# A change to a kernel

A Trainium2 kernel in Tile. Each change is traced through the code before it is run; then its result is given, and at the end why.

## The inputs

From the reference program:

~~~python
D_MODEL = 1024
BATCH = 1
SEQ = 512
DEPTH = 2
D_FF = 2816
N_SUB = 3
W_A = D_MODEL // 2
W_B = D_MODEL // 2
H_A = 8
DH_A = W_A // H_A
G_B = 8
DG_B = W_B // G_B
CONV_A = 4
CONV_B = 31
LRU_C = 8.0
W_C = D_MODEL
H_C = 8
DH_C = W_C // H_C
CHUNK = 128
EPS = 1e-6
kernel_name = "hybrid_rglru_conformer_gmlp_block"
_first_inputs = setup_inputs
_narrow_inputs = setup_inputs
~~~

The reference program's inputs, by name, type and shape:

~~~text
x: float32 [1, 512, 1024]
c: float32 [1, 1024]
ada_w: float32 [2, 1024, 9216]
ada_b: float32 [2, 9216]
norm_pre: float32 [2, 3, 1024]
norm_post: float32 [2, 3, 1024]
ffn_w13: float32 [2, 2, 1024, 5632]
ffn_w2: float32 [2, 2, 2816, 1024]
ab_w_in: float32 [1, 1024, 2048]
a_conv_w: float32 [1, 4, 512]
a_conv_b: float32 [1, 512]
a_gate_w: float32 [1, 8, 64, 128]
a_gate_b: float32 [1, 8, 128]
a_lam: float32 [1, 512]
b_conv_w: float32 [1, 31, 512]
b_conv_b: float32 [1, 512]
b_norm_g: float32 [1, 512]
b_norm_b: float32 [1, 512]
ab_w_out: float32 [1, 1024, 1024]
c_w_in: float32 [1, 1024, 2048]
c_b_in: float32 [1, 2048]
c_norm_g: float32 [1, 1024]
c_norm_b: float32 [1, 1024]
c_w_s: float32 [1, 8, 128, 128]
c_b_s: float32 [1, 8, 128]
c_w_out: float32 [1, 1024, 1024]
~~~

## The kernel

This version passes the check below.

~~~python
from contextlib import ExitStack
import concourse.bass as bass
import concourse.tile as tile
from concourse import mybir
from concourse._compat import with_exitstack
F32 = mybir.dt.float32
F32R = mybir.dt.float32r
I32 = mybir.dt.int32
AF = mybir.ActivationFunctionType
ALU = mybir.AluOpType
ADD, SUB, MUL, MAX, MIN = ALU.add, ALU.subtract, ALU.mult, ALU.max, ALU.min
P = 128
D = 1024
T = 512
KT = D // P
DFF = 2816
CHUNKS = ((0, 7), (7, 14), (14, 22))
NPAIR = 22
EPS = 1e-6
NTAIL = 6
AT1 = (0, 1, 5)
AT2 = (0, 2, 6)
HALVES = ((0, 256), (256, 512))
_VEC = [
    ("ada_b", 144), ("pre", 48), ("post", 48), ("acw", 16), ("acb", 4), ("lam", 4), ("gbr", 4), ("gbi", 4),
    ("bcw", 124), ("bcb", 4), ("bng", 4), ("bnb", 4), ("cbu", 8), ("cng", 8), ("cnb", 8),
]
_OFF = {}
_n = 0
for _name, _w in _VEC:
    _OFF[_name] = (_n, _w)
    _n += _w
NVEC = _n
@with_exitstack
def trunk_kernel(ctx: ExitStack, tc: tile.TileContext, a: dict, out: bass.AP):
    nc = tc.nc
    V, S, PE, G = nc.vector, nc.scalar, nc.tensor, nc.gpsimd
    ctx.enter_context(tc.manual_schedule(engines={nc.tensor.engine}))
    cst = ctx.enter_context(tc.tile_pool(name="cst", bufs=1))
    sb = ctx.enter_context(tc.tile_pool(name="sb", bufs=1))
    ps = ctx.enter_context(tc.tile_pool(name="ps", bufs=1, space=bass.MemoryType.PSUM))
    uid = [0]
    def nm(base):
        uid[0] += 1
        return f"{base}_{uid[0]}"
    def t_tmp(w=T):
        return sb.tile([P, w], F32, tag="tmp", bufs=7, name=nm("tmp"))
    def t_small(w):
        return sb.tile([P, w], F32, tag=f"small{w}", bufs=4, name=nm("sm"))
    def t_hid(dt=F32):
        return sb.tile([P, T], dt, tag="hid", bufs=17, name=nm("hid"))
    def t_y():
        return sb.tile([P, T], F32, tag="y", bufs=8, name=nm("y"))
    def t_raw():
        return sb.tile([P, 1024], F32, tag="raw", bufs=4, name=nm("raw"))
    def t_mm(shape=(P, T)):
        return ps.tile(list(shape), F32, tag="mm", bufs=6, name=nm("mm"))
    def t_st():
        return ps.tile([P, T], F32, tag="st", bufs=2, name=nm("st"))
    cb = cst.tile([P, D], F32, name="cb")
    nc.sync.dma_start(cb, a["c"].partition_broadcast(P))
    vec = cst.tile([P, NVEC], F32, name="vec")
    nc.sync.dma_start(vec, a["vec"])
    def vc(name, i=0, w=None):
        o, n = _OFF[name]
        return vec[:, o + i : o + i + (n - i if w is None else w)]
    ones = cst.tile([P, P], F32, name="ones")
    V.memset(ones, 1.0)
    ident = cst.tile([P, P], F32, name="ident")
    G.affine_select(
        out=ident, in_=ones, pattern=[[-1, P]], compare_op=ALU.is_equal, fill=0.0, base=0, channel_multiplier=1
    )
    th0 = t_raw()
    S.activation(th0, cb, AF.Tanh, scale=0.5)
    V.scalar_tensor_tensor(cb, th0, 1.0, cb, op0=ADD, op1=MUL)
    V.tensor_scalar(cb, cb, 0.5, None, op0=MUL)
    modc = cst.tile([P, 144], F32, name="modc")
    drv = cst.tile([P, 144], F32, name="drv")
    def dcol(ph, typ, f, w=1):
        o = ph * 24 + typ * 8 + f
        return drv[:, o : o + w]
    def ada_block(ph, typ, f):
        i = ph * 24 + typ * 8 + f
        w = t_raw()
        nc.sync.dma_start(w, a["ada_w"][i])
        V.scalar_tensor_tensor(w, w, 1.0, cb, op0=MUL, op1=MUL, accum_out=modc[:, i : i + 1])
    def ada_fin(ph, typ, f, w):
        i = ph * 24 + typ * 8 + f
        m = modc[:, i : i + w]
        d = dcol(ph, typ, f, w)
        n = ph * 8 + f
        if typ == 0:
            V.tensor_tensor(d, m, vc("ada_b", i, w), op=ADD)
            return
        V.tensor_tensor(m, m, vc("ada_b", i, w), op=ADD)
        V.scalar_tensor_tensor(d, m, 1.0, vc("pre" if typ == 1 else "post", n, w), op0=ADD, op1=MUL)
        if typ == 2 and ph % 3 != 1:
            V.tensor_scalar(d, d, 0.5, None, op0=MUL)
    def ada_jobs(ph, typs):
        jobs = []
        for typ in typs:
            for f in range(KT):
                def job(typ=typ, f=f):
                    ada_block(ph, typ, f)
                    if f == KT - 1:
                        ada_fin(ph, typ, 0, KT)
                jobs.append(job)
        return jobs
    bg = []
    def run_bg(n=1):
        for _ in range(n):
            if bg:
                bg.pop(0)()
    def load_w(src, cols):
        raw = t_raw()
        nc.sync.dma_start(raw[:, :cols], src)
        wh = sb.tile([P, 1024], F32R, tag="wh", bufs=8, name=nm("wh"))
        wl = sb.tile([P, 1024], F32R, tag="wl", bufs=8, name=nm("wl"))
        S.activation(wh[:, :cols], raw[:, :cols], AF.Copy)
        V.tensor_tensor(wl[:, :cols], raw[:, :cols], wh[:, :cols].bitcast(F32), op=SUB)
        return wh, wl
    def split(hi, lo, src, scale=None):
        if scale is None:
            S.activation(hi, src, AF.Copy)
            V.tensor_tensor(lo, src, hi.bitcast(F32), op=SUB)
        else:
            S.activation(hi, src, AF.Copy, scale=scale)
            V.scalar_tensor_tensor(lo, src, scale, hi.bitcast(F32), op0=MUL, op1=SUB)
    def mm3(o, w, c0, hi, lo, start, stop, shared=False):
        wh, wl = w[0][:, c0 : c0 + P], w[1][:, c0 : c0 + P]
        PE.matmul(o, lhsT=wl, rhs=hi, start=start, stop=False, skip_group_check=shared)
        PE.matmul(o, lhsT=wh, rhs=hi, start=False, stop=False, skip_group_check=shared)
        PE.matmul(o, lhsT=wh, rhs=lo, start=False, stop=stop, skip_group_check=shared)
    def rsqrt(y, v):
        w = v.shape[1]
        V.tensor_single_scalar(y.bitcast(I32), v.bitcast(I32), 1, op=ALU.logical_shift_right)
        V.tensor_scalar(y.bitcast(I32), y.bitcast(I32), -1.0, float(0x5F3759DF), op0=MUL, op1=ADD)
        V.tensor_scalar(v, v, -0.5, None, op0=MUL)
        q = t_small(w)
        for _ in range(3):
            V.tensor_tensor(q, y, y, op=MUL)
            V.tensor_tensor(q, q, v, op=MUL)
            V.scalar_tensor_tensor(y, q, 1.5, y, op0=ADD, op1=MUL)
    def rms_stat(acc, w):
        n = w // P
        st = t_st()
        for i in range(n):
            PE.matmul(st[:, i : i + 1], lhsT=acc[:, i * P : (i + 1) * P], rhs=ones[:, 0:1], start=True, stop=True)
        v = t_small(n)
        V.tensor_scalar(v, st[:, :n], 1.0 / D, EPS, op0=MUL, op1=ADD)
        y = t_small(n)
        rsqrt(y, v)
        return y
    def rms_bcast(y):
        n = y.shape[1]
        bc = t_st()
        for i in range(n):
            PE.matmul(
                bc[:, i * P : (i + 1) * P], lhsT=y[:, i : i + 1].to_broadcast([P, P]), rhs=ident, start=True, stop=True
            )
        return bc[:, : n * P]
    xs = [cst.tile([P, T], F32, name=f"x{f}") for f in range(KT)]
    hh = [cst.tile([P, T], F32R, name=f"hh{f}") for f in range(KT)]
    hl = [cst.tile([P, T], F32R, name=f"hl{f}") for f in range(KT)]
    for f in range(KT):
        nc.sync.dma_start(xs[f], a["x"][f])
    class SumSq:
        def __init__(self, w):
            self.w = w
            self.acc = None
        def add(self, src):
            if self.acc is None:
                self.acc = sb.tile([P, self.w], F32, tag="acc", bufs=2, name=nm("acc"))
                S.activation(self.acc, src, AF.Square)
                return
            t = t_tmp(self.w)
            S.activation(t, src, AF.Square)
            V.tensor_tensor(self.acc, self.acc, t, op=ADD)
    def pre_h(ph, f, bc, lo, hi):
        t = t_tmp(hi - lo)
        V.scalar_tensor_tensor(t, xs[f][:, lo:hi], dcol(ph, 1, f), bc, op0=MUL, op1=MUL)
        S.activation(hh[f][:, lo:hi], t, AF.Identity, bias=dcol(ph, 0, f))
        V.scalar_tensor_tensor(
            hl[f][:, lo:hi], t, dcol(ph, 0, f), hh[f][:, lo:hi].bitcast(F32), op0=ADD, op1=SUB
        )
    def chain(ph, ys, ssq, lo, hi, last):
        y = rms_stat(ssq.acc, hi - lo)
        yield
        bc = rms_bcast(y)
        sq = SumSq(hi - lo)
        for f in range(KT):
            t = t_tmp(hi - lo)
            V.scalar_tensor_tensor(t, ys[f][:, lo:hi], dcol(ph, 2, f), bc, op0=MUL, op1=MUL)
            V.tensor_tensor(xs[f][:, lo:hi], xs[f][:, lo:hi], t, op=ADD)
            if last:
                nc.sync.dma_start(out[f * P : (f + 1) * P, lo:hi], xs[f][:, lo:hi])
            else:
                sq.add(xs[f][:, lo:hi])
        if last:
            return
        yield
        y = rms_stat(sq.acc, hi - lo)
        yield
        bc = rms_bcast(y)
        for f in range(KT):
            pre_h(ph + 1, f, bc, lo, hi)
    def weave(steps, gen, at):
        for n, step in enumerate(steps):
            step()
            for _ in range(at.count(n)):
                next(gen, None)
        for _ in gen:
            pass
    class PairHead:
        def __init__(self, src, evac):
            self.src, self.evac_pair = src, evac
            self.w = {}
            self.banks = {}
        def units(self, ks):
            for k in ks:
                self.w[k] = load_w(self.src[k], 768)
        def alloc(self, lo, hi):
            if hi - lo == T:
                prs = [(t_mm(), t_mm()) for _ in range(3)]
                self.banks[lo] = [(g[:, :], u[:, :]) for g, u in prs]
                return False
            prs = [t_mm((P, 2, 256)) for _ in range(3)]
            self.banks[lo] = [(t[:, 0, :], t[:, 1, :]) for t in prs]
            return True
        def mm_k(self, k, lo, hi, shared):
            for p in range(3):
                for s in range(2):
                    mm3(
                        self.banks[lo][p][s], self.w[k], (2 * p + s) * P, hh[k][:, lo:hi], hl[k][:, lo:hi],
                        start=(k == 0 and not (shared and s == 1)), stop=(k == KT - 1), shared=shared,
                    )
        def mm(self, lo, hi):
            shared = self.alloc(lo, hi)
            return [lambda k=k: self.mm_k(k, lo, hi, shared) for k in range(KT)]
        def evac(self, lo, hi):
            for p in range(3):
                self.evac_pair(p, *self.banks[lo][p], lo, hi)
    class FFN:
        def __init__(self, ph, n):
            self.ph = ph
            self.r, self.w2 = a[f"w13r{n}"], [a[f"w2{c}{n}"] for c in range(3)]
            self.hid = {}
            self.head = PairHead(a[f"w13h{n}"], self.evac)
        def evac(self, j, g, u, lo, hi):
            if j not in self.hid:
                self.hid[j] = (t_hid(F32R), t_hid(F32R))
            h, l = self.hid[j]
            t = t_tmp(hi - lo)
            S.activation(t, g, AF.Tanh, scale=0.5)
            V.scalar_tensor_tensor(t, t, 1.0, g, op0=ADD, op1=MUL)
            V.scalar_tensor_tensor(t, t, 0.5, u, op0=MUL, op1=MUL)
            split(h[:, lo:hi], l[:, lo:hi], t)
        def pair(self, j):
            wg = load_w(self.r[2 * (j - 3)], 1024)
            g = t_mm()
            for k in range(KT):
                mm3(g, wg, k * P, hh[k], hl[k], k == 0, k == KT - 1)
            run_bg()
            wu = load_w(self.r[2 * (j - 3) + 1], 1024)
            u = t_mm()
            for k in range(KT):
                mm3(u, wu, k * P, hh[k], hl[k], k == 0, k == KT - 1)
            self.evac(j, g, u, 0, T)
        def down(self, c, f, w, lo, hi):
            j0, j1 = CHUNKS[c]
            o = t_mm((P, hi - lo))
            for j in range(j0, j1):
                h, l = self.hid[j]
                mm3(o, w, (j - j0) * P, h[:, lo:hi], l[:, lo:hi], j == j0, j == j1 - 1)
            if c == 0:
                S.activation(self.ys[f][:, lo:hi], o, AF.Copy)
            else:
                V.tensor_tensor(self.ys[f][:, lo:hi], self.ys[f][:, lo:hi], o, op=ADD)
        def w2_unit(self, c, f):
            j0, j1 = CHUNKS[c]
            return load_w(self.w2[c][f], (j1 - j0) * P)
        def rest(self):
            self.ys = [t_y() for _ in range(KT)]
            self.ssq = [SumSq(256) for _ in range(2)]
            for c, (j0, j1) in enumerate(CHUNKS):
                for j in range(max(j0, 3), j1):
                    self.pair(j)
                for f in range(KT if c < 2 else KT - NTAIL):
                    w = self.w2_unit(c, f)
                    self.down(c, f, w, 0, T)
                    if f % 3 == 1:
                        run_bg()
                    if c == 2:
                        for i, (lo, hi) in enumerate(HALVES):
                            self.ssq[i].add(self.ys[f][:, lo:hi])
            self.wt = {f: self.w2_unit(2, f) for f in range(KT - NTAIL, KT)}
        def tail(self, i):
            lo, hi = HALVES[i]
            def step(f):
                self.down(2, f, self.wt[f], lo, hi)
                self.ssq[i].add(self.ys[f][:, lo:hi])
            return [lambda f=f: step(f) for f in range(KT - NTAIL, KT)]
    class Proj:
        def rest_proj(self):
            self.ys = [None] * KT
            self.ssq = [SumSq(256) for _ in range(2)]
            for f in range(KT - NTAIL):
                w = load_w(self.wo[f], 1024)
                self.one(f, w, 0, T)
                for i, (lo, hi) in enumerate(HALVES):
                    self.ssq[i].add(self.ys[f][:, lo:hi])
            self.wt = {f: load_w(self.wo[f], 1024) for f in range(KT - NTAIL, KT)}
        def one(self, f, w, lo, hi):
            o = t_mm((P, hi - lo))
            for k in range(KT):
                mm3(o, w, k * P, self.pr[k][0][:, lo:hi], self.pr[k][1][:, lo:hi], k == 0, k == KT - 1)
            if self.ys[f] is None:
                self.ys[f] = t_y()
            S.activation(self.ys[f][:, lo:hi], o, AF.Copy)
        def tail(self, i):
            lo, hi = HALVES[i]
            def step(f):
                self.one(f, self.wt[f], lo, hi)
                self.ssq[i].add(self.ys[f][:, lo:hi])
            return [lambda f=f: step(f) for f in range(KT - NTAIL, KT)]
    def feat(src, w, c0=0):
        o = t_mm()
        for k in range(KT):
            mm3(o, w, c0 + k * P, hh[k], hl[k], k == 0, k == KT - 1)
        return o
    class MixAB(Proj):
        def __init__(self, ph):
            self.ph = ph
            self.wo = a["ab_out"]
            self.v = {}
            self.pr = [None] * KT
            self.head = PairHead(a["ab_h"], self.evac)
        def evac(self, j, val, gate, lo, hi):
            if j not in self.v:
                self.v[j] = t_y()
            t = t_tmp(hi - lo)
            S.activation(t, gate, AF.Tanh, scale=0.5)
            V.scalar_tensor_tensor(self.v[j][:, lo:hi], t, 1.0, val, op0=ADD, op1=MUL)
        def consts(self):
            self.bw = cst.tile([P, 124], F32, name="bw")
            V.tensor_scalar(self.bw, vc("bcw"), 0.5, None, op0=MUL)
            self.hb = cst.tile([P, 4], F32, name="hb")
            V.tensor_scalar(self.hb, vc("bnb"), 0.5, None, op0=MUL)
            self.grp = cst.tile([P, 2], F32, name="grp")
            V.memset(self.grp, 0.0)
            V.memset(self.grp[0:64, 0:1], 1.0 / 64)
            V.memset(self.grp[64:128, 1:2], 1.0 / 64)
            blk = t_tmp(P)
            V.memset(blk, 0.0)
            V.memset(blk[0:64, 0:64], 1.0 / 64)
            V.memset(blk[64:128, 64:128], 1.0 / 64)
            self.cen = cst.tile([P, P], F32, name="cen")
            V.tensor_tensor(self.cen, ident, blk, op=SUB)
            self.decay()
        def decay(self):
            lam = vc("lam")
            k = lambda n: cst.tile([P, 4], F32, name=n)
            x, n, r, e, q, s = k("dx"), k("dn"), k("dr"), k("de"), k("dq"), k("ds")
            it = cst.tile([P, 4], I32, name="di")
            S.activation(x, lam, AF.Abs)
            V.tensor_scalar(x, x, 87.0, None, op0=MIN)
            V.tensor_scalar(n, x, 1.4426950408889634, 12582912.0, op0=MUL, op1=ADD)
            V.tensor_scalar(n, n, 12582912.0, None, op0=SUB)
            V.scalar_tensor_tensor(r, n, -0.693359375, x, op0=MUL, op1=ADD)
            V.scalar_tensor_tensor(r, n, 2.12194440e-4, r, op0=MUL, op1=ADD)
            V.tensor_scalar(r, r, -1.0, None, op0=MUL)
            coef = [1.0 / 5040, 1.0 / 720, 1.0 / 120, 1.0 / 24, 1.0 / 6, 0.5, 1.0, 1.0]
            V.tensor_scalar(e, r, coef[0], coef[1], op0=MUL, op1=ADD)
            for c in coef[2:]:
                V.tensor_tensor(e, e, r, op=MUL)
                V.tensor_scalar(e, e, c, None, op0=ADD)
            V.tensor_scalar(n, n, -1.0, 127.0, op0=MUL, op1=ADD)
            V.tensor_copy(it, n)
            V.tensor_single_scalar(it, it, 23, op=ALU.logical_shift_left)
            V.tensor_tensor(e, e, it.bitcast(F32), op=MUL)
            V.tensor_scalar(s, e, 2.0, None, op0=ADD)
            V.reciprocal(s, s)
            V.tensor_tensor(s, s, e, op=MUL)
            V.tensor_tensor(q, s, s, op=MUL)
            V.tensor_scalar(r, q, 1.0 / 17, 1.0 / 15, op0=MUL, op1=ADD)
            for c in (13, 11, 9, 7, 5, 3, 1):
                V.tensor_tensor(r, r, q, op=MUL)
                V.tensor_scalar(r, r, 1.0 / c, None, op0=ADD)
            V.tensor_tensor(r, r, s, op=MUL)
            V.tensor_scalar(n, lam, -1.0, 0.0, op0=MUL, op1=MAX)
            V.scalar_tensor_tensor(r, r, 2.0, n, op0=MUL, op1=ADD)
            self.chalf = k("dch")
            V.tensor_scalar(self.chalf, r, 4.0, None, op0=MUL)
            self.cneg = k("dcn")
            V.tensor_scalar(self.cneg, r, -8.0, None, op0=MUL)
        def conv31(self, j):
            v = self.v[j]
            o = t_hid()
            w = lambda s: self.bw[:, j * 31 + 30 - s : j * 31 + 31 - s]
            S.activation(o, v, AF.Identity, bias=vc("bcb", j, 1), scale=w(0))
            for s in range(1, 31):
                V.scalar_tensor_tensor(o[:, s:], v[:, : T - s], w(s), o[:, s:], op0=MUL, op1=ADD)
            return o
        def norm_b(self, j, o):
            c = t_mm()
            PE.matmul(c, lhsT=self.cen, rhs=o, start=True, stop=True)
            cs = t_tmp()
            S.activation(cs, c, AF.Copy)
            sq = t_tmp()
            S.activation(sq, c, AF.Square)
            st = t_st()
            for i in range(4):
                PE.matmul(
                    st[:, 2 * i : 2 * i + 2], lhsT=sq[:, i * P : (i + 1) * P], rhs=self.grp, start=True, stop=True
                )
            v8 = t_small(8)
            V.tensor_scalar(v8, st[:, :8], EPS, None, op0=ADD)
            y8 = t_small(8)
            rsqrt(y8, v8)
            ex = t_tmp()
            V.tensor_copy(
                ex.rearrange("p (i c) -> p i c", c=64), y8.unsqueeze(2).to_broadcast([P, 8, 64])
            )
            bc = t_st()
            for i in range(4):
                PE.matmul(
                    bc[:, i * P : (i + 1) * P], lhsT=ex[:, i * P : (i + 1) * P], rhs=ident, start=True, stop=True
                )
            n = t_tmp()
            V.scalar_tensor_tensor(n, cs, vc("bng", j, 1), bc, op0=MUL, op1=MUL)
            t = t_tmp()
            S.activation(t, n, AF.Tanh, bias=self.hb[:, j : j + 1], scale=0.5)
            S.activation(n, n, AF.Identity, bias=vc("bnb", j, 1))
            V.scalar_tensor_tensor(n, t, 1.0, n, op0=ADD, op1=MUL)
            h, l = t_hid(F32R), t_hid(F32R)
            split(h, l, n, scale=0.5)
            self.pr[4 + j] = (h, l)
        def conv4(self, j, o):
            x = t_y()
            w = lambda s: vc("acw", j * 4 + 3 - s, 1)
            V.tensor_scalar(x, o, w(0), vc("acb", j, 1), op0=MUL, op1=ADD)
            for s in range(1, 4):
                V.scalar_tensor_tensor(x[:, s:], o[:, : T - s], w(s), x[:, s:], op0=MUL, op1=ADD)
            return x
        def gates(self, j, x):
            gr, gi = t_mm(), t_mm()
            PE.matmul(gr, lhsT=self.gw[0][:, j * P : (j + 1) * P], rhs=x, start=True, stop=True)
            PE.matmul(gi, lhsT=self.gw[1][:, j * P : (j + 1) * P], rhs=x, start=True, stop=True)
            r, i = t_tmp(), t_tmp()
            S.activation(r, gr, AF.Sigmoid, bias=vc("gbr", j, 1))
            S.activation(i, gi, AF.Sigmoid, bias=vc("gbi", j, 1))
            V.tensor_tensor(x, i, x, op=MUL)
            return r
        def recur(self, j, x, r, ga):
            t = t_tmp()
            S.activation(t, r, AF.Tanh, scale=self.chalf[:, j : j + 1])
            S.activation(r, r, AF.Exp, scale=self.cneg[:, j : j + 1])
            V.scalar_tensor_tensor(t, r, 1.0, t, op0=ADD, op1=MUL)
            V.tensor_scalar(r, t, -1.0, 1.0, op0=MUL, op1=ADD)
            V.scalar_tensor_tensor(t, t, 2.0, t, op0=SUB, op1=MUL)
            V.tensor_scalar(t, t, -1.0, 1e-30, op0=MUL, op1=MAX)
            S.activation(t, t, AF.Sqrt)
            V.tensor_tensor(t, t, x, op=MUL)
            V.tensor_tensor_scan(x, r, t, 0.0, op0=MUL, op1=ADD)
            V.tensor_tensor(x, x, ga, op=MUL)
            h, l = t_hid(F32R), t_hid(F32R)
            split(h, l, x)
            self.pr[j] = (h, l)
        def rest(self):
            self.gw = [t_hid(), t_hid()]
            for i in range(2):
                nc.sync.dma_start(self.gw[i], a["gate_w"][:, i * T : (i + 1) * T])
            wv = load_w(a["ab_r"][0], 1024)
            val = feat(None, wv)
            wg = load_w(a["ab_r"][1], 1024)
            gate = feat(None, wg)
            self.evac(3, val, gate, 0, T)
            x, r, ga = {}, {}, {}
            acc = {}
            for j in range(4):
                o = feat(None, load_w(a["ab_r"][2 + j], 1024))
                x[j] = self.conv4(j, o)
                r[j] = self.gates(j, x[j])
            for j in range(4):
                o = feat(None, load_w(a["ab_r"][6 + j], 1024))
                ga[j] = t_hid()
                S.activation(ga[j], o, AF.Gelu_apprx_tanh)
                self.recur(j, x[j], r[j], ga[j])
            for j in range(4):
                acc[j] = self.conv31(j)
                self.norm_b(j, acc[j])
            self.rest_proj()
    class MixC(Proj):
        def __init__(self, ph):
            self.ph = ph
            self.wo = a["c_out"]
            self.head = self
            self.w = {}
            self.banks = {}
            self.v = {}
            self.pr = [None] * KT
        def units(self, ks):
            for k in ks:
                self.w[k] = load_w(a["c_v"][k], 1024)
        def mm(self, lo, hi):
            toks = range(lo // P, hi // P)
            groups = [[(t, fh) for t in toks for fh in range(2)]]
            if lo:
                groups = [[(t, fh) for t in toks] for fh in range(2)]
            def step(grp, k):
                if k == 0:
                    for g in grp:
                        self.banks[g] = t_mm()
                wh, wl = self.w[k]
                for t, fh in grp:
                    o = self.banks[t, fh]
                    h, l = hh[k][:, t * P : (t + 1) * P], hl[k][:, t * P : (t + 1) * P]
                    c = slice(fh * T, (fh + 1) * T)
                    PE.matmul(o, lhsT=h, rhs=wl[:, c], start=(k == 0), stop=False)
                    PE.matmul(o, lhsT=h, rhs=wh[:, c], start=False, stop=False)
                    PE.matmul(o, lhsT=l, rhs=wh[:, c], start=False, stop=(k == KT - 1))
            return [lambda g=g, k=k: step(g, k) for g in groups for k in range(KT)]
        def consts(self):
            self.bias = t_raw()
            nc.sync.dma_start(self.bias, a["c_bv"].partition_broadcast(P))
        def spatial(self):
            bs = t_raw()
            nc.sync.dma_start(bs, a["c_bs"].partition_broadcast(P))
            self.ws = [t_hid(), t_hid()]
            self.e = [t_hid(), t_hid()]
            for i in range(2):
                raw = t_tmp()
                nc.sync.dma_start(raw, a["c_ws"][:, i * T : (i + 1) * T])
                G.affine_select(
                    out=self.ws[i], in_=raw, pattern=[[0, 4], [1, P]], compare_op=ALU.is_ge, fill=0.0, base=0,
                    channel_multiplier=-1,
                )
                rs = t_st()
                PE.matmul(rs, lhsT=ones, rhs=self.ws[i], start=True, stop=True)
                for h in range(4):
                    c = slice(h * P, (h + 1) * P)
                    V.scalar_tensor_tensor(
                        self.e[i][:, c], rs[:, c], vc("cnb", 4 * i + h, 1), bs[:, i * T + h * P : i * T + (h + 1) * P],
                        op0=MUL, op1=ADD,
                    )
        def evac(self, lo, hi):
            for t in range(lo // P, hi // P):
                stats = t_small(12)
                for fh in range(2):
                    self.v[t, fh] = t_hid()
                    v = self.v[t, fh]
                    V.tensor_tensor(v, self.banks[t, fh], self.bias[:, fh * T : (fh + 1) * T], op=ADD)
                    S.activation(v, v, AF.Gelu_apprx_tanh)
                    V.bn_stats(stats[:, 6 * fh : 6 * fh + 6], v)
                mv = t_small(2)
                V.bn_aggr(mv, stats)
                ve = t_small(1)
                V.tensor_scalar(ve, mv[:, 1:2], EPS, None, op0=ADD)
                y = t_small(1)
                rsqrt(y, ve)
                for fh in range(2):
                    v = self.v[t, fh]
                    V.tensor_scalar(v, v, mv[:, 0:1], y, op0=SUB, op1=MUL)
        def mixed(self, j, u):
            o = t_mm()
            i, c = j // 4, (j % 4) * P
            for t in range(4):
                PE.matmul(
                    o[:, t * P : (t + 1) * P], lhsT=self.v[t, i][:, c : c + P], rhs=self.ws[i][:, c : c + P],
                    start=True, stop=True,
                )
            m = t_tmp()
            V.scalar_tensor_tensor(
                m.rearrange("p (i c) -> p i c", c=P), o.rearrange("p (i c) -> p i c", c=P), vc("cng", j, 1),
                self.e[i][:, c : c + P].unsqueeze(1).to_broadcast([P, 4, P]), op0=MUL, op1=ADD,
            )
            V.tensor_tensor(m, m, u, op=MUL)
            h, l = t_hid(F32R), t_hid(F32R)
            split(h, l, m)
            self.pr[j] = (h, l)
        def rest(self):
            self.spatial()
            u = {}
            for j in range(KT):
                o = feat(None, load_w(a["c_u"][j], 1024))
                u[j] = t_y()
                S.activation(u[j], o, AF.Gelu_apprx_tanh, bias=vc("cbu", j, 1))
                if j >= 1:
                    self.mixed(j - 1, u[j - 1])
            self.mixed(KT - 1, u[KT - 1])
            self.rest_proj()
    phases = [FFN(0, 0), MixAB(1), FFN(2, 1), FFN(3, 2), MixC(4), FFN(5, 3)]
    ssq = SumSq(T)
    for f in range(KT):
        ssq.add(xs[f])
    bc = rms_bcast(rms_stat(ssq.acc, T))
    bcs = t_tmp()
    S.activation(bcs, bc, AF.Copy)
    ph = phases[0]
    ph.head.alloc(0, T)
    for f in range(KT):
        ada_block(0, 1, f)
        ada_fin(0, 1, f, 1)
        ada_block(0, 0, f)
        ada_fin(0, 0, f, 1)
        ph.head.units([f])
        pre_h(0, f, bcs, 0, T)
        ph.head.mm_k(f, 0, T, False)
    ph.head.evac(0, T)
    bg.extend(ada_jobs(0, (2,)))
    for n, ph in enumerate(phases):
        last = n == len(phases) - 1
        if not last:
            bg.extend(ada_jobs(n + 1, (1, 0, 2)))
        ph.rest()
        run_bg(100)
        if not last:
            nxt = phases[n + 1]
            if hasattr(nxt, "consts"):
                nxt.consts()
            nxt.head.units(range(2))
        for step in ph.tail(0):
            step()
        weave(ph.tail(1), chain(n, ph.ys, ph.ssq[0], 0, 256, last), AT1)
        if last:
            for _ in chain(n, ph.ys, ph.ssq[1], 256, 512, last):
                pass
            break
        nxt.head.units(range(2, KT))
        weave(nxt.head.mm(0, 256), chain(n, ph.ys, ph.ssq[1], 256, 512, last), AT2)
        nxt.head.evac(0, 256)
        for step in nxt.head.mm(256, 512):
            step()
        nxt.head.evac(256, 512)
def _lay_out(i):
    import numpy as np
    i = {k: np.asarray(v) for k, v in i.items()}
    col = lambda v: np.ascontiguousarray(v).reshape(-1, P).T
    o = {}
    o["x"] = i["x"][0].T.reshape(KT, P, T)
    o["c"] = i["c"]
    o["ada_w"] = i["ada_w"].transpose(0, 2, 1).reshape(144, P, D)
    gb = i["a_gate_b"][0]
    taps = lambda w: w[0].reshape(w.shape[1], 4, P).transpose(2, 1, 0).reshape(P, -1)
    o["vec"] = np.concatenate(
        [
            col(i["ada_b"]), col(i["norm_pre"]), col(i["norm_post"]), taps(i["a_conv_w"]), col(i["a_conv_b"]),
            col(i["a_lam"]), col(gb[:, :64]), col(gb[:, 64:]), taps(i["b_conv_w"]), col(i["b_conv_b"]),
            col(i["b_norm_g"]), col(i["b_norm_b"]), col(i["c_b_in"][0, :D]), col(i["c_norm_g"]), col(i["c_norm_b"]),
        ],
        axis=1,
    )
    def kmajor(w, tiles):
        k = w.reshape(w.shape[0] // P, P, w.shape[1] // P, P)
        return k[:, :, tiles].reshape(k.shape[0], P, len(tiles) * P)
    def mmajor(w, tiles):
        k = w.reshape(w.shape[0] // P, P, w.shape[1] // P, P)
        return k[:, :, tiles].transpose(2, 1, 0, 3).reshape(len(tiles), P, k.shape[0] * P)
    for n in range(4):
        w13, w2 = i["ffn_w13"][n // 2, n % 2], i["ffn_w2"][n // 2, n % 2]
        o[f"w13h{n}"] = kmajor(w13, [0, 22, 1, 23, 2, 24])
        o[f"w13r{n}"] = mmajor(w13, [t for j in range(3, NPAIR) for t in (j, j + NPAIR)])
        for c, (j0, j1) in enumerate(CHUNKS):
            o[f"w2{c}{n}"] = mmajor(w2[j0 * P : j1 * P], list(range(KT)))
    w = i["ab_w_in"][0]
    o["ab_h"] = kmajor(w, [8, 12, 9, 13, 10, 14])
    o["ab_r"] = mmajor(w, [11, 15, 4, 5, 6, 7, 0, 1, 2, 3])
    o["ab_out"] = mmajor(i["ab_w_out"][0], list(range(KT)))
    gw = np.zeros((P, 8, P), np.float32)
    for h in range(8):
        s = slice((h % 2) * 64, (h % 2) * 64 + 64)
        gw[s, h // 2, s] = i["a_gate_w"][0, h, :, :64]
        gw[s, 4 + h // 2, s] = i["a_gate_w"][0, h, :, 64:]
    o["gate_w"] = gw.reshape(P, 1024)
    w = i["c_w_in"][0]
    o["c_v"] = kmajor(w, list(range(8, 16)))
    o["c_u"] = mmajor(w, list(range(8)))
    o["c_out"] = mmajor(i["c_w_out"][0], list(range(KT)))
    o["c_ws"] = i["c_w_s"][0].transpose(2, 0, 1).reshape(P, 1024)
    o["c_bv"] = i["c_b_in"][:, D:]
    o["c_bs"] = i["c_b_s"].reshape(1, D)
    return {k: np.ascontiguousarray(v) for k, v in o.items()}
def kernel(**inputs):
    import numpy as _np
    import concourse.bacc as _bacc
    import concourse.tile as _tile
    from concourse import mybir as _mybir
    from concourse.bass_utils import run_bass_kernel_spmd as _run
    nc = _bacc.Bacc("TRN2", target_bir_lowering=False, num_devices=1)
    arrays, args = {}, {}
    for name, v in _lay_out(inputs).items():
        arrays[f"in_{name}_dram"] = v
        args[name] = nc.dram_tensor(
            f"in_{name}_dram", v.shape, _mybir.dt.from_np(v.dtype), kind="ExternalInput"
        ).ap()
    out = nc.dram_tensor("out_0_dram", (D, T), F32, kind="ExternalOutput").ap()
    with _tile.TileContext(nc) as tc:
        trunk_kernel(tc, args, out)
    r = _run(nc, [arrays], core_ids=[0])
    return _np.ascontiguousarray(r.results[0]["out_0_dram"].T)[None]
~~~

## The check

Each version is built for the chip and then run in the instruction-level simulator with its race detector on. The run must end, and the outputs must be finite and agree with the reference within bounds. A version can fail by a data race, a semaphore race, a deadlock, NaN or inf, wrong values, a read of memory that it has not written, or a refusal by the build. The simulator fills memory that was never written with NaN and refuses most reads of bytes that still belong to an earlier tile. Tile gives a tile its slot at its first write; tiles of one tag take their slots in the order in which the code first writes them, while other ready work may be reordered; a deadlock over slots is found when the kernel is built.

## Change 1, to the kernel above

~~~diff
--- before.py
+++ after.py
@@ -18,6 +18,11 @@
 NPAIR = 22
 EPS = 1e-6
 NTAIL = 6
+TMP = 4
+TMPH = 7
+NPOOL = 12
+PUMP = 6
+NPART = 3
 AT1 = (0, 1, 5)
 AT2 = (0, 2, 6)
 HALVES = ((0, 256), (256, 512))
@@ -44,9 +49,11 @@
         uid[0] += 1
         return f"{base}_{uid[0]}"
     def t_tmp(w=T):
-        return sb.tile([P, w], F32, tag="tmp", bufs=7, name=nm("tmp"))
+        if w == 256:
+            return sb.tile([P, w], F32, tag="tmph", bufs=TMPH, name=nm("tmph"))
+        return sb.tile([P, w], F32, tag="tmp", bufs=TMP, name=nm("tmp"))
     def t_small(w):
-        return sb.tile([P, w], F32, tag=f"small{w}", bufs=4, name=nm("sm"))
+        return sb.tile([P, w], F32, tag=f"small{w}", bufs=6, name=nm("sm"))
     def t_hid(dt=F32):
         return sb.tile([P, T], dt, tag="hid", bufs=17, name=nm("hid"))
     def t_y():
@@ -131,26 +138,31 @@
         PE.matmul(o, lhsT=wl, rhs=hi, start=start, stop=False, skip_group_check=shared)
         PE.matmul(o, lhsT=wh, rhs=hi, start=False, stop=False, skip_group_check=shared)
         PE.matmul(o, lhsT=wh, rhs=lo, start=False, stop=stop, skip_group_check=shared)
-    def rsqrt(y, v):
-        w = v.shape[1]
-        V.tensor_single_scalar(y.bitcast(I32), v.bitcast(I32), 1, op=ALU.logical_shift_right)
-        V.tensor_scalar(y.bitcast(I32), y.bitcast(I32), -1.0, float(0x5F3759DF), op0=MUL, op1=ADD)
+    def rsqrt(src, scale):
+        w = src.shape[1]
+        v, y, q = t_small(w), t_small(w), t_small(w)
+        V.tensor_scalar(v, src, scale, EPS, op0=MUL, op1=ADD)
+        V.tensor_scalar(y.bitcast(I32), v.bitcast(I32), -0.5, float(0x5F3759DF), op0=MUL, op1=ADD)
         V.tensor_scalar(v, v, -0.5, None, op0=MUL)
-        q = t_small(w)
         for _ in range(3):
-            V.tensor_tensor(q, y, y, op=MUL)
-            V.tensor_tensor(q, q, v, op=MUL)
-            V.scalar_tensor_tensor(y, q, 1.5, y, op0=ADD, op1=MUL)
+            if w <= 2:
+                for i in range(w):
+                    c = slice(i, i + 1)
+                    V.tensor_scalar(q[:, c], y[:, c], y[:, c], v[:, c], op0=MUL, op1=MUL)
+                for i in range(w):
+                    c = slice(i, i + 1)
+                    V.tensor_scalar(y[:, c], q[:, c], 1.5, y[:, c], op0=ADD, op1=MUL)
+            else:
+                V.tensor_tensor(q, y, y, op=MUL)
+                V.tensor_tensor(q, q, v, op=MUL)
+                V.scalar_tensor_tensor(y, q, 1.5, y, op0=ADD, op1=MUL)
+        return y
     def rms_stat(acc, w):
         n = w // P
         st = t_st()
         for i in range(n):
             PE.matmul(st[:, i : i + 1], lhsT=acc[:, i * P : (i + 1) * P], rhs=ones[:, 0:1], start=True, stop=True)
-        v = t_small(n)
-        V.tensor_scalar(v, st[:, :n], 1.0 / D, EPS, op0=MUL, op1=ADD)
-        y = t_small(n)
-        rsqrt(y, v)
-        return y
+        return rsqrt(st[:, :n], 1.0 / D)
     def rms_bcast(y):
         n = y.shape[1]
         bc = t_st()
@@ -170,12 +182,12 @@
             self.acc = None
         def add(self, src):
             if self.acc is None:
-                self.acc = sb.tile([P, self.w], F32, tag="acc", bufs=2, name=nm("acc"))
+                self.acc = t_tmp(T) if self.w == T else sb.tile([P, 256], F32, tag="acc", bufs=4, name=nm("acc"))
                 S.activation(self.acc, src, AF.Square)
                 return
             t = t_tmp(self.w)
             S.activation(t, src, AF.Square)
-            V.tensor_tensor(self.acc, self.acc, t, op=ADD)
+            G.tensor_tensor(self.acc, self.acc, t, op=ADD)
     def pre_h(ph, f, bc, lo, hi):
         t = t_tmp(hi - lo)
         V.scalar_tensor_tensor(t, xs[f][:, lo:hi], dcol(ph, 1, f), bc, op0=MUL, op1=MUL)
@@ -395,45 +407,53 @@
             V.tensor_scalar(self.cneg, r, -8.0, None, op0=MUL)
         def conv31(self, j):
             v = self.v[j]
-            o = t_hid()
             w = lambda s: self.bw[:, j * 31 + 30 - s : j * 31 + 31 - s]
-            S.activation(o, v, AF.Identity, bias=vc("bcb", j, 1), scale=w(0))
-            for s in range(1, 31):
-                V.scalar_tensor_tensor(o[:, s:], v[:, : T - s], w(s), o[:, s:], op0=MUL, op1=ADD)
-            return o
-        def norm_b(self, j, o):
-            c = t_mm()
-            PE.matmul(c, lhsT=self.cen, rhs=o, start=True, stop=True)
+            pool = [s for s in range(31) if s * NPOOL // 31 != (s - 1) * NPOOL // 31]
+            ap, ad = t_hid(), t_mm()
+            S.activation(ap, v, AF.Identity, bias=vc("bcb", j, 1), scale=w(0))
+            V.memset(ad[:, 0:1], 0.0)
+            V.tensor_scalar(ad[:, 1:], v[:, : T - 1], w(1), None, op0=MUL)
+            yield
+            for s in range(2, 31):
+                if s in pool:
+                    p = t_tmp()
+                    S.activation(p[:, s:], v[:, : T - s], AF.Copy, scale=w(s))
+                    G.tensor_tensor(ap[:, s:], ap[:, s:], p[:, s:], op=ADD)
+                else:
+                    V.scalar_tensor_tensor(ad[:, s:], v[:, : T - s], w(s), ad[:, s:], op0=MUL, op1=ADD)
+                    yield
+            V.tensor_tensor(ap, ap, ad, op=ADD)
+            self.cv[j] = ap
+            yield
+        def norm_b(self, j):
+            c = t_st()
+            PE.matmul(c, lhsT=self.cen, rhs=self.cv[j], start=True, stop=True)
             cs = t_tmp()
             S.activation(cs, c, AF.Copy)
             sq = t_tmp()
             S.activation(sq, c, AF.Square)
+            yield
             st = t_st()
             for i in range(4):
                 PE.matmul(
                     st[:, 2 * i : 2 * i + 2], lhsT=sq[:, i * P : (i + 1) * P], rhs=self.grp, start=True, stop=True
                 )
-            v8 = t_small(8)
-            V.tensor_scalar(v8, st[:, :8], EPS, None, op0=ADD)
-            y8 = t_small(8)
-            rsqrt(y8, v8)
+            y8 = rsqrt(st[:, :8], 1.0)
             ex = t_tmp()
-            V.tensor_copy(
-                ex.rearrange("p (i c) -> p i c", c=64), y8.unsqueeze(2).to_broadcast([P, 8, 64])
-            )
+            V.tensor_copy(ex.rearrange("p (i c) -> p i c", c=64), y8.unsqueeze(2).to_broadcast([P, 8, 64]))
+            yield
             bc = t_st()
             for i in range(4):
                 PE.matmul(
                     bc[:, i * P : (i + 1) * P], lhsT=ex[:, i * P : (i + 1) * P], rhs=ident, start=True, stop=True
                 )
-            n = t_tmp()
-            V.scalar_tensor_tensor(n, cs, vc("bng", j, 1), bc, op0=MUL, op1=MUL)
+            V.scalar_tensor_tensor(cs, cs, vc("bng", j, 1), bc, op0=MUL, op1=MUL)
             t = t_tmp()
-            S.activation(t, n, AF.Tanh, bias=self.hb[:, j : j + 1], scale=0.5)
-            S.activation(n, n, AF.Identity, bias=vc("bnb", j, 1))
-            V.scalar_tensor_tensor(n, t, 1.0, n, op0=ADD, op1=MUL)
+            S.activation(t, cs, AF.Tanh, bias=self.hb[:, j : j + 1], scale=0.5)
+            S.activation(cs, cs, AF.Identity, bias=vc("bnb", j, 1))
+            V.scalar_tensor_tensor(cs, t, 1.0, cs, op0=ADD, op1=MUL)
             h, l = t_hid(F32R), t_hid(F32R)
-            split(h, l, n, scale=0.5)
+            split(h, l, cs, scale=0.5)
             self.pr[4 + j] = (h, l)
         def conv4(self, j, o):
             x = t_y()
@@ -451,7 +471,7 @@
             S.activation(i, gi, AF.Sigmoid, bias=vc("gbi", j, 1))
             V.tensor_tensor(x, i, x, op=MUL)
             return r
-        def recur(self, j, x, r, ga):
+        def recur(self, j, x, r):
             t = t_tmp()
             S.activation(t, r, AF.Tanh, scale=self.chalf[:, j : j + 1])
             S.activation(r, r, AF.Exp, scale=self.cneg[:, j : j + 1])
@@ -462,6 +482,9 @@
             S.activation(t, t, AF.Sqrt)
             V.tensor_tensor(t, t, x, op=MUL)
             V.tensor_tensor_scan(x, r, t, 0.0, op0=MUL, op1=ADD)
+        def gated(self, j, x, o):
+            ga = t_tmp()
+            S.activation(ga, o, AF.Gelu_apprx_tanh)
             V.tensor_tensor(x, x, ga, op=MUL)
             h, l = t_hid(F32R), t_hid(F32R)
             split(h, l, x)
@@ -470,26 +493,79 @@
             self.gw = [t_hid(), t_hid()]
             for i in range(2):
                 nc.sync.dma_start(self.gw[i], a["gate_w"][:, i * T : (i + 1) * T])
-            wv = load_w(a["ab_r"][0], 1024)
-            val = feat(None, wv)
-            wg = load_w(a["ab_r"][1], 1024)
-            gate = feat(None, wg)
+            x = {}
+            self.cv = {}
+            conv = [self.conv31(j) for j in range(4)]
+            norms = []
+            def pump(n):
+                for _ in range(n):
+                    while conv:
+                        if next(conv[0], 0) is None:
+                            break
+                        conv.pop(0)
+                        norms.append(self.norm_b(3 - len(conv)))
+            def nstep(n=1):
+                for _ in range(n):
+                    if norms and next(norms[0], 0) == 0:
+                        norms.pop(0)
+            val = feat(None, load_w(a["ab_r"][0], 1024))
+            pump(PUMP)
+            gate = feat(None, load_w(a["ab_r"][1], 1024))
+            pump(PUMP)
             self.evac(3, val, gate, 0, T)
-            x, r, ga = {}, {}, {}
-            acc = {}
             for j in range(4):
                 o = feat(None, load_w(a["ab_r"][2 + j], 1024))
+                if j:
+                    self.recur(j - 1, x[j - 1], self.gates(j - 1, x[j - 1]))
                 x[j] = self.conv4(j, o)
-                r[j] = self.gates(j, x[j])
+                pump(PUMP)
+                nstep()
             for j in range(4):
                 o = feat(None, load_w(a["ab_r"][6 + j], 1024))
-                ga[j] = t_hid()
-                S.activation(ga[j], o, AF.Gelu_apprx_tanh)
-                self.recur(j, x[j], r[j], ga[j])
-            for j in range(4):
-                acc[j] = self.conv31(j)
-                self.norm_b(j, acc[j])
-            self.rest_proj()
+                if j == 0:
+                    self.recur(3, x[3], self.gates(3, x[3]))
+                self.gated(j, x[j], o)
+                pump(PUMP)
+                nstep()
+            self.ys = [None] * KT
+            self.ssq = [SumSq(256) for _ in range(2)]
+            self.wt = {f: load_w(self.wo[f], 1024) for f in range(KT)}
+            part = {}
+            for f in range(NPART):
+                part[f] = t_mm()
+                self.acc_k(part[f], f, range(4), 0, T)
+                pump(PUMP)
+                nstep()
+            pump(1000)
+            nstep(100)
+            for f in range(KT - NTAIL):
+                self.acc_k(part[f], f, range(4, KT), 0, T)
+                self.put(f, part[f], 0, T)
+                for i, (lo, hi) in enumerate(HALVES):
+                    self.ssq[i].add(self.ys[f][:, lo:hi])
+            self.part = part
+        def acc_k(self, o, f, ks, lo, hi):
+            for k in ks:
+                mm3(
+                    o, self.wt[f], k * P, self.pr[k][0][:, lo:hi], self.pr[k][1][:, lo:hi], k == 0,
+                    k == KT - 1 and (hi == T or f >= NPART), shared=f < NPART,
+                )
+        def put(self, f, o, lo, hi):
+            if self.ys[f] is None:
+                self.ys[f] = t_y()
+            S.activation(self.ys[f][:, lo:hi], o, AF.Copy)
+        def tail(self, i):
+            lo, hi = HALVES[i]
+            def step(f):
+                if f in self.part:
+                    o = self.part[f][:, lo:hi]
+                    self.acc_k(o, f, range(4, KT), lo, hi)
+                else:
+                    o = t_mm((P, hi - lo))
+                    self.acc_k(o, f, range(KT), lo, hi)
+                self.put(f, o, lo, hi)
+                self.ssq[i].add(self.ys[f][:, lo:hi])
+            return [lambda f=f: step(f) for f in range(KT - NTAIL, KT)]
     class MixC(Proj):
         def __init__(self, ph):
             self.ph = ph
@@ -554,10 +630,7 @@
                     V.bn_stats(stats[:, 6 * fh : 6 * fh + 6], v)
                 mv = t_small(2)
                 V.bn_aggr(mv, stats)
-                ve = t_small(1)
-                V.tensor_scalar(ve, mv[:, 1:2], EPS, None, op0=ADD)
-                y = t_small(1)
-                rsqrt(y, ve)
+                y = rsqrt(mv[:, 1:2], 1.0)
                 for fh in range(2):
                     v = self.v[t, fh]
                     V.tensor_scalar(v, v, mv[:, 0:1], y, op0=SUB, op1=MUL)
~~~

### Trace

1. The hunks, in order.
- Constants TMP=4, TMPH=7, NPOOL=12, PUMP=6, NPART=3.
- `t_tmp`: 256-wide tiles move to tag `tmph` (7), the rest keep `tmp` with 4 instead of 7. `small*` goes from 4 to 6.
- `rsqrt(src, scale)` allocates v, y, q itself; seed in one op; per-column Newton for w<=2.
- `SumSq`: the T-wide acc comes from `tmp`, the 256-wide from `acc` (4); the add moves to GpSimd.
- `conv31` and `norm_b` become generators; conv uses an `mm` bank `ad`; `c` moves to `st`.
- `recur` loses ga; `gated` is new.
- `MixAB.rest` interleaves; `acc_k`, `put` and `tail` are new, with `part` banks.
- MixC evac calls the new `rsqrt`.

2. SBUF space, in bytes per partition, with 32-byte padding.
- cst: cb 4096, vec 432*4=1728, ones and ident 1024, modc and drv 1152, x/hh/hl 24*2048=49152, bw 512, hb and grp 64, cen 512, nine decay tiles 288. Sum 58528.
- sb: raw 16384, wh and wl 65536, hid 34816, y 16384, tmp 8192, tmph 7168, acc 4096, small (32*4+64)*6=1152. Sum 153728.
- Total 212256. The Trainium skill's SBUF page gives about 208 KiB usable, which is 212992. It fits with about 600 bytes to spare.

3. `rsqrt`. The seed is `-0.5*int(v)+0x5F3759DF` in fp32; for v=1.0 that is about 1064786399, rounded to a multiple of 64, which is harmless to three Newton steps. Then v becomes -0.5v. Column form: q=y*y*v, then y=(q+1.5)*y, the same algebra as the wide form. Both pointer scalars are fp32, so they share a dtype, as the VectorE page requires of two in one instruction. `src` may be PSUM (`st[:, :n]`), the only tensor input. EPS is added once on all three paths: scale 1/D, 1.0 and 1.0. The values hold.

4. `small` slots: each call takes three. small2 also holds mv, but the chain finishes in `weave` before `evac(0, 256)`. Only one y per width is outstanding, against six slots.

5. `tmp` with 4 slots: does any place need five? Start: ssq acc plus one t. Then bcs lives through eight `pre_h` calls with one t at a time. (A strictly rotating slot choice would already block the passing code with 7, since the seventh `pre_h` tile would need the bcs slot; so slots come from a free pool.) MixAB: after norm stage 1, cs and sq are held, because sq is read by the matmul in stage 2. After stage 2, cs and ex are held. Between stages, `gates` takes r and i: four. `recur` takes t only after `V.tensor_tensor(x, i, x, op=MUL)` has released i: cs, sq, r, t, again four. `gated` adds one, and each p is released by its own GpSimd add. Stage 3 has cs, ex, t. The peak is exactly four, and no release waits on a later tile.

6. `conv31` taps. s is in the pool when floor(12s/31) changes: s=0 is (covered by the Identity op), 1 and 2 are not, 3 is, 29 is, 30 is not. So 11 pool taps lie in 2..30 and 18 on Vector. `ad` column 0 is zeroed and 1: written by tap 1, so every `ad` element is written before the final add. p is written and read over the same `[:, s:]`. `ad` is PSUM, touched by Vector only, fp32, with one PSUM input per instruction; GpSimd touches only ap and p in SBUF. Yields: 1+18+1=20 per conv.

7. Generator control. A yield gives None, so `pump` breaks; exhaustion gives 0, the conv is popped and norm `3 - len(conv)` is added: 0, 1, 2, 3. Cumulative pumps: 12 before the first loop, 36 after it, 60 after the second, 78 after the parts, then 1000 finishes. conv3 starts only at pump 61, long after `evac(3, ...)` wrote v[3]. Norm0 is appended at pump 21 (loop one, j=1), norm1 at 41, norm2 at 61. `nstep(100)` drains the rest, so pr[4..7] exist before `acc_k(part[f], f, range(4, KT), 0, T)`; pr[0..3] exist before `range(4)`.

8. `hid`, 17 slots. gw 2 and ap0 give 3; ap1 makes 4; norm0's pair makes 5. gw ends with gates 3. After gated(3): pr[0..3] 8, pr[4..5] 4, ap2 1, so 13. ap3 makes 14, norm2's pair brings 15, and the final state is 16. It fits.

9. `y`, 8 slots: v 4 plus x 4 is 8. The ys start after every conv and every `gated` is done. The previous FFN's ys are last read in the woven chain, before the head's evac writes v. That count is sufficient.

10. `mm`, 6 banks. Loops: o, gr, gi, ad, at most 4. Parts: 3 plus ad is 4. After parts 0 and 1 are read, part[2] stays through both tails with one other bank at a time; the next head takes 3 after that. `st` tiles are each consumed before the next yield in `norm_b`, so two suffice despite the in-order PE.

11. `wh`/`wl`, 8 slots: the dictionary `wt` loads all 8, when every feat weight has been used. Parts 0 and 1 finish their weights in `rest`, leaving 6; `units(range(2))` adds 2, which is 8. The remaining six heads load after tail(1). No cycle.

12. Does part[2] accumulate correctly in halves? Only k=0 carries start, over all 512 columns, so the bits are set across the bank. k=4..7 on [0:256] then [256:512] add where set, as the PSUM page describes. Nothing else writes that bank. The first half is read before the stop flag, which comes with hi==T; the page permits a synchronised read of a partial sum and gives last_mm no effect, and `shared=f < NPART` skips the group check. The PE write of the second half and the ScalarE read of the first touch one tile's bank, and Tile orders them.

13. `SumSq`: acc needs ssq0, ssq1 and the chain's sq, at most 3 of 4. The GpSimd adds are all SBUF fp32, and Tile tracks their order. `tmph` tiles are brief.

14. Weighing. No fault was found. The riskiest access is the read of part[2]'s first half before its group stops, closed by `shared=f < NPART` and the full-width start. Next come the exact count of tmp, the count of y, and the roughly 600 bytes of space. The forecast is that the version passes.

Verdict before the run: it passes the check (chance of passing: 77 in 100).

### Result

The version passed the check.

## Why change 1 passed

A near version deadlocked:

~~~text
DeadlockException: Deadlock detected!
Tile tmp_624_3886 (needed by I-3888, InstActivation from kernel.py::471) is waiting for a slot of tag 'tmp' of pool 'sb' (bufs=4); all of that tag's slots are held by tmp_589_3733, tmp_597_3761, tmp_605_3800, tmp_623_3885.
Tile wh_713_4269 (needed by I-4271, InstActivation from kernel.py::126) is waiting for a slot of tag 'wh' of pool 'sb' (bufs=8); all of that tag's slots are held by wh_654_4008, wh_671_4096, wh_687_4176, wh_698_4239, wh_701_4245, wh_704_4251, wh_707_4257, wh_710_4263.
[cut]
~~~

From that version to this one:

~~~diff
--- before.py
+++ after.py
@@ -472,5 +472,5 @@
             V.tensor_tensor(x, i, x, op=MUL)
             return r
-        def recur(self, j, x, r, ga):
+        def recur(self, j, x, r):
             t = t_tmp()
             S.activation(t, r, AF.Tanh, scale=self.chalf[:, j : j + 1])
@@ -483,4 +483,7 @@
             V.tensor_tensor(t, t, x, op=MUL)
             V.tensor_tensor_scan(x, r, t, 0.0, op0=MUL, op1=ADD)
+        def gated(self, j, x, o):
+            ga = t_tmp()
+            S.activation(ga, o, AF.Gelu_apprx_tanh)
             V.tensor_tensor(x, x, ga, op=MUL)
             h, l = t_hid(F32R), t_hid(F32R)
@@ -491,5 +494,5 @@
             for i in range(2):
                 nc.sync.dma_start(self.gw[i], a["gate_w"][:, i * T : (i + 1) * T])
-            x, r = {}, {}
+            x = {}
             self.cv = {}
             conv = [self.conv31(j) for j in range(4)]
@@ -514,5 +517,5 @@
                 o = feat(None, load_w(a["ab_r"][2 + j], 1024))
                 if j:
-                    r[j - 1] = self.gates(j - 1, x[j - 1])
+                    self.recur(j - 1, x[j - 1], self.gates(j - 1, x[j - 1]))
                 x[j] = self.conv4(j, o)
                 pump(PUMP)
@@ -521,8 +524,6 @@
                 o = feat(None, load_w(a["ab_r"][6 + j], 1024))
                 if j == 0:
-                    r[3] = self.gates(3, x[3])
-                ga = t_hid()
-                S.activation(ga, o, AF.Gelu_apprx_tanh)
-                self.recur(j, x[j], r[j], ga)
+                    self.recur(3, x[3], self.gates(3, x[3]))
+                self.gated(j, x[j], o)
                 pump(PUMP)
                 nstep()
@@ -546,5 +547,8 @@
         def acc_k(self, o, f, ks, lo, hi):
             for k in ks:
-                mm3(o, self.wt[f], k * P, self.pr[k][0][:, lo:hi], self.pr[k][1][:, lo:hi], k == 0, k == KT - 1)
+                mm3(
+                    o, self.wt[f], k * P, self.pr[k][0][:, lo:hi], self.pr[k][1][:, lo:hi], k == 0,
+                    k == KT - 1 and (hi == T or f >= NPART), shared=f < NPART,
+                )
         def put(self, f, o, lo, hi):
             if self.ys[f] is None:
~~~

The tightest place is tag `tmp`, with `TMP = 4`. Norm 0 keeps `cs` across yields, with `sq` or `ex` beside it, and `gates` needs `r` and `i`: four. The line that keeps this sound is `self.recur(j - 1, x[j - 1], self.gates(j - 1, x[j - 1]))`: `i` is freed by `V.tensor_tensor(x, i, x, op=MUL)`, `t` takes its slot, and the scan then frees both `r` and `t`.

The near version wrote `r[j - 1] = self.gates(j - 1, x[j - 1])` and ran `recur` only in the second loop, so each `r` stayed held. Counting names back, tmp_589, tmp_605 and tmp_623 are r[0], r[1] and r[2], tmp_597 is norm 0's `cs`, and tmp_624 is `i` of gates 2. `ex` is absent because its reader on the tensor queue needs no `tmp` slot. `cs` is freed only after stage 3's `t`, and r[0] only after `recur`, whose `t` also comes after `i`. First writes of one tag follow code order, so nothing moves. The rule comes from the stated check, the cycle from code and message. The `wh` line is a consequence: three feat weights and five of `wt` fill its eight slots.

The trace in hindsight. Step 5 decided it: the peak of four `tmp` tiles recounts correctly. One clause there is false: "no release waits on a later tile". `r` is freed only after `recur`'s later `t`, and `cs` only after stage 3's later `t`; these fit because a slot is free when each `t` is first written. That dependence is what deadlocked the near version. The space total of 212256, the 20 yields and the `hid` count up to 16 also recount correctly. Step 14 put the half read of part[2] first and `tmp` behind it; the near run shows `tmp` was the place that broke. The pass settles the slot counts, and in the simulator the half read; the chip is not run.

To carry over. When a tag's slots are cut while code is turned into interleaved generators, list for each tile held across a yield or loop trip which later tile of the same tag its last reader needs, and count the held tiles at that point.
